# A change to a kernel

A Trainium2 kernel in raw Bass. Each change is traced through the code before it is run; then its result is given, and at the end why.

## The inputs

From the reference program:

~~~python
D_MODEL = 1024
BATCH = 1
SEQ = 512
DEPTH = 1
HEAD_DIM = 64
DIFF_HEADS = 4
DIFF_V_DIM = 2 * HEAD_DIM
DSA_HEADS = 4
DSA_LATENT = 128
DSA_V_DIM = 64
IDX_HEADS = 8
IDX_DIM = 32
DSA_TOPK_MAX = 256
MOBA_HEADS = 4
MOBA_BLOCK = 256
MOBA_TOPK_MAX = 3
N_BUCKETS = 32
MAX_DISTANCE = 128
N_BIAS_HEADS = DIFF_HEADS + DSA_HEADS + MOBA_HEADS
D_FF = 4 * D_MODEL
Q_BLOCK = 128
MOBA_Q_CHUNK = 32
EPS = 1e-6
A_Q = DIFF_HEADS * 2 * HEAD_DIM
A_K = DIFF_HEADS * 2 * HEAD_DIM
A_V = DIFF_HEADS * DIFF_V_DIM
B_Q = DSA_HEADS * DSA_LATENT
B_KV = DSA_LATENT
B_IQ = IDX_HEADS * IDX_DIM
B_IK = IDX_DIM
B_IW = IDX_HEADS
C_QKV = MOBA_HEADS * HEAD_DIM
G_COLS = 3 * D_MODEL
SPLIT_SIZES = (A_Q, A_K, A_V, B_Q, B_KV, B_IQ, B_IK, B_IW, C_QKV, C_QKV, C_QKV, G_COLS)
IN_COLS = A_Q + A_K + A_V + B_Q + B_KV + B_IQ + B_IK + B_IW + 3 * C_QKV + G_COLS
DEPTH_2 = 2
DEEPNORM_ALPHA = (2 * DEPTH_2) ** 0.25
DEEPNORM_BETA = (8 * DEPTH_2) ** -0.25
LN_EPS = 1e-5
CONV_CH = D_MODEL
def setup_inputs(seed=0):
    out = dict(first_inputs(seed))
    for name, value in second_inputs(seed + 1).items():
        if name != "x":
            out[name + "_2"] = value
    return out
def setup_inputs(seed=0):
    import zlib
    import numpy as np
    out = dict(_drawn_inputs(seed))
    spreads = {}
    factors = {'norm_mix': 4.771,
     'gate_b': 8.0,
     'diff_subln': 7.499,
     'dsa_kv_norm': 8.0,
     'norm_mlp': 3.163,
     'even_conv_b_2': 8.0,
     'even_conv_ln_g_2': 8.0,
     'even_conv_ln_b_2': 8.0,
     'even_ssm_conv_b_2': 8.0,
     'even_d_skip_2': 8.0,
     'even_ssm_norm_g_2': 8.0,
     'odd_head_norm_g_2': 8.0}
    for name, (base, spread) in spreads.items():
        noise = np.random.default_rng([zlib.crc32(name.encode()), seed]).standard_normal(out[name].shape)
        drawn = base * np.exp(spread * noise) if base else spread * noise
        out[name] = __import__('jax').numpy.asarray(drawn.astype(out[name].dtype))
    for name, factor in factors.items():
        out[name] = (out[name] * factor).astype(out[name].dtype)
    return out
~~~

## The kernel

This version passes the check below. Parts that the changes do not touch are left out, as marked.

~~~python
import math
from contextlib import ExitStack
import numpy as np
import concourse.bass as bass
from concourse import mybir
F32 = mybir.dt.float32
F32R = mybir.dt.float32r
ALU = mybir.AluOpType
ACT = mybir.ActivationFunctionType
AX = mybir.AxisListType
P = 128
D = 1024
S = 512
KC = D // P
NT = S // P
# ... lines 16 to 19 left out
IDX_HEADS = 8
IDX_DIM = 32
BUCKETS = 32
# ... lines 23 to 53 left out
ARENA = 25728
HALF = S // 2
HALVES = (slice(0, HALF), slice(HALF, S))
TAIL = LEAD = 3
Q_PLACES = {1: (2, 5, 8, 10), 2: (1, 3, 5, 8, 10)}
OUT_ORDER = [(t + j, half) for t in (0, 2) for half in range(2) for j in range(2)]
HALF_SHIFT = 16
SLOT_PITCH = KC * WC + P
O_PACKS = 12800
O_LEAD = 8192 + HALF_SHIFT
MOD_ROWS = (2, 3)
# ... lines 65 to 70 stand in the diff
    n = np.maximum(n, 0)
    nf = np.maximum(n, 1).astype(np.float32)
    half = BUCKETS // 2
    large = half + (np.log(nf / np.float32(half)) / np.float32(math.log(128 / half)) * np.float32(half)).astype(np.int32)
    return np.where(n < half, n, np.minimum(large, BUCKETS - 1))
def shape_constants():
    i = np.arange(P)
    ident = np.eye(P, dtype=np.float32)
# ... lines 79 to 83 left out
    square = np.concatenate([ident, upper, seg_mask, causal, again], axis=1)
    width = 640
    dist = (S - 1) - np.arange(width)
    onehot = np.zeros((BUCKETS + 1, width), np.float32)
    bucket = t5_bucket(dist)
    for m in range(width):
        onehot[bucket[m], m] = 1.0
    onehot[BUCKETS] = np.where(dist < 0, NEG, 0.0)
# ... lines 92 to 97 left out
        self.sem, self.name, self.known = sem, name, known
        self.count, self.marks = 0, {}
    def up(self, *mark, by=1):
        self.count += by
        if mark:
            self.marks[mark] = self.count
        return by
# ... lines 105 to 109 left out
    def wait_ge(self, progress, *mark):
        value = mark[0] if isinstance(mark[0], int) else progress.at(*mark)
        if value > self.seen.get(progress.name, 0):
            self.seen[progress.name] = value
            self.e.wait_ge(progress.sem, value)
class Ring:
    def __init__(self, name, bufs, rings, after=None):
        self.bufs, self.after, self.known = bufs, after, rings.known and rings.known[name]
        self.place, self.freed, self.n = {}, {}, 0
        self.holds, self.out, self.before = [None] * len(bufs), set(), {}
# ... lines 120 to 126 left out
        name, count = self.known["freed"][self.holds[i]]
# ... lines 128 to 134 left out
        name, count = self.known["freed"][key]
        return self.progress[name], count
    def hold(self, i, *key):
        progress, count = self.until(i)
        self.before[key] = progress.name, count
# ... lines 140 to 144 left out
        name, count = self.known["before"][key]
# ... lines 146 to 148 left out
    def take(self, *key):
        while self.n % len(self.bufs) in self.out:
            self.n += 1
        i = self.n % len(self.bufs)
        self.n += 1
        freed = self.until(i)
        self.holds[i], self.place[key] = key, i
        return self.bufs[i], freed
    def of(self, *key):
        return self.bufs[0 if self.known is None else self.known["place"][key]]
    def free(self, progress, *key):
        self.freed[key] = progress.name, progress.count
    def table(self):
# ... lines 162 to 169 left out
        self.split, self.first, self.final, self.pair, self.apart = split, first, final, pair, apart
# ... lines 171 to 187 left out
    plans = {"mod": [Unit("mod", 2 * k + h, [A["ada_w"][0][k * P:(k + 1) * P, h * D:(h + 1) * D]], split=False)
                     for k in range(KC) for h in (1, 0)]}
# ... lines 190 to 223 left out
        plans[name] = [b_gates[1 + j], next(rest)]
# ... lines 225 to 230 left out
        plans[stage] = units[:-TAIL]
# ... lines 232 to 342 left out
def program(nc, A, out, schedule):
    ctx = ExitStack()
    with ctx:
# ... lines 346 to 348 left out
        def signal(name):
            known = None if schedule is None else schedule["marks"][name]
            progresses[name] = Progress(ctx.enter_context(nc.semaphore("s_" + name)), name, known)
            return progresses[name]
        pe, act, dve, pool = (signal(n) for n in ("pe", "act", "dve", "pool"))
# ... lines 354 to 361 stand in the diff
        rings = Rings(progresses, schedule and schedule["rings"])
        plans, units, unit_of = plan(A)
        strips = nc.dram_tensor("strips", (12, COPIES, STRIP), F32, kind="Internal").ap()
        hT = sb("hT", [P, KC, S])
# ... lines 366 to 389 left out
        const = sb("const", [P, 3 * P + S])
        ones = sb("ones", [P, P])
        vec = sb("vec", [P, 6, P])
        stat = sb("stat", [P, 3, S])
        sq = sb("sq", [P, 2, S])
        eps_t = sb("eps", [P, 4])
        lamb = sb("lamb", [P, 3 * P])
        modc = sb("modc", [P, 7 * KC])
        soft = sb("soft", [P, 64])
        gates = sb("gates", [P, 2, S])
        gbh = sb("gbh", [P, 24])
        ident = const[:, 0:P]
# ... lines 402 to 405 left out
        def area(off, *shape, r=False):
            n = int(np.prod(shape))
            assert off + n <= ARENA, (off, shape)
            v = (arena_r if r else arena)[:, off:off + n]
            if len(shape) == 2:
                v = v.rearrange("p (a b) -> p a b", a=shape[0])
            if len(shape) == 3:
                v = v.rearrange("p (a b c) -> p a b c", a=shape[0], b=shape[1])
            return v, off + n
# ... lines 415 to 427 left out
        lin = Ring("lin", banks[0:4], rings)
# ... lines 429 to 431 left out
        att4 = Ring("att4", banks[4:8], rings)
        sq_rings = {}
        before = None
# ... lines 435 to 443 left out
        packs, _ = area(O_PACKS, 6, P)
# ... lines 445 to 464 left out
        def columns(name, m, k):
            n, at, _ = col[name]
# ... lines 467 to 491 left out
        bias, o = area(o, 12, S)
# ... lines 493 to 513 left out
        wuv = sq[:, 0, :].rearrange("p (a b) -> p a b", a=4)
        table = lamb[0:BUCKETS + 1, 0:12]
        onehot = ws[0:BUCKETS + 1, 0:2, :].rearrange("p a b -> p (a b)")[:, 0:640]
        strip = PT[0:12, 0:2, :].rearrange("p a b -> p (a b)")[:, 0:640]
# ... lines 518 to 520 left out
        lam = lamb[:, 96:100]
# ... lines 522 to 539 left out
        prm = lamb[:, P:P + 48].rearrange("p (a b) -> p a b", a=3)
# ... lines 541 to 589 left out
        gv, o = area(o, NT, D)
# ... lines 591 to 596 left out
        wg2, o = area(o, 512)
        again, _ = area(ARENA - S, S)
        KE = bcs
        gT, o = area(o, KC, S)
        dec, o = area(o, 4, 8)
        ATT = kend
        pairs = lambda a: a.rearrange("p (i j) s -> p i j s", j=2)
        gates_, exps, sums_, logs = (pairs(a) for a in (gT[:, 0:4, :], gT[:, 4:8, :], go[:, 0:4, :], go[:, 4:8, :]))
# ... lines 605 to 611 stand in the diff
        RESIDUAL = {"wo": "r0", ("ff2", 0): "r1"}
        DEEPNORM = {("out", 1): (1, 0), ("xo", 0): (1, 1), ("ff2", 1): (1, 2),
                    ("out", 2): (2, 0), ("xo", 1): (2, 1), ("ff2", 2): (2, 2)}
        stage_of = lambda u: RESIDUAL.get(u.name) or DEEPNORM[u.name]
        BLOCK_NORMS = tuple(DEEPNORM.values())
        def half_place(u, half):
            if u.apart:
                return lin if half == 0 or u.m == KC - 1 else att4, (*u.out, half), slice(0, HALF)
            return lin, u.out, HALVES[half]
        BEFORE = {(1, 1): (1, 0), (1, 2): (1, 1), (2, 0): (1, 2), (2, 1): (2, 0), (2, 2): (2, 1)}
        NORMED = {(1, 0): "X5", (1, 1): "X6", (1, 2): "X7", (2, 0): "X9", (2, 1): "X10"}
        acc_s, acc_q = stat[:, 0, :], stat[:, 1, :]
        squares_of = lambda st: conv_q if st == "conv" else acc_q
        conv_bank = [banks[3], banks[7]]
        mean, msq, rstd = (stat[:, j, :] for j in range(3))
        def unit_mark(name, m):
            return "unit", unit_of[name, m].n
# ... lines 629 to 662 left out
        assert sorted(v for ts in slot_taps.values() for v in ts) == [(m, t) for m in range(KC) for t in range(1, CONV_W)]
# ... lines 664 to 678 left out
        def sync_program(e):
            w = Once(e)
            e.dma_start(xin, A["x"][0].rearrange("(t p) n -> p t n", p=P)).then_inc(d_x.sem, d_x.up("x", by=16))
            w.wait_ge(pool, "packs zero")
            for name, _ in pack_lists[0]:
                n, at, rows = col[name]
                e.dma_start(packs[at:at + rows, n, :], pack_rows(name)).then_inc(d_pack[n].sem, d_pack[n].up("all", by=16))
            e.dma_start(lamb[0:BUCKETS, 0:12], A["rel_bias"]).then_inc(d_table.sem, d_table.up("table", by=16))
            e.dma_start(onehot, A["c_onehot"]).then_inc(d_onehot.sem, d_onehot.up("onehot", by=16))
            def late_loads():
                e.dma_start(const[:, P:], A["c_square"][:, P:3 * P + S]).then_inc(d_rest.sem, d_rest.up("rest", by=16))
                for n in (1, 2):
                    for name, _ in pack_lists[n]:
                        _, at, rows = col[name]
                        e.dma_start(packs[at:at + rows, n, :], pack_rows(name)).then_inc(d_pack[n].sem, d_pack[n].up("all", by=16))
                e.dma_start(packs[:, 3, :], conv_rows[0:P, :]).then_inc(d_pack[3].sem, d_pack[3].up("all", by=16))
                e.dma_start(packs[0:CONV_W * KC - P, 4, :], conv_rows[P:CONV_W * KC, :]).then_inc(
                    d_pack[4].sem, d_pack[4].up("all", by=16))
            for u in units:
                if u is plans["project"][2]:
                    late_loads()
                if u.raw == RAW_SLOTS:
                    w.wait_ge(pe, "unit", u.room.n)
                if u.raw_before:
# ... lines 703 to 707 left out
                    else:
                        w.wait_ge(pe, "unit", old.n)
                c = 0
                for d in u.dram:
                    dst = chunks(flat(u, 0), u.kc, u.cols)[:, :, c:c + d.shape[1]]
                    e.dma_start(dst, d.rearrange("(k p) n -> p k n", p=P)).then_inc(
# ... lines 714 to 722 stand in the diff
            w = Once(e)
            turning = []
            def flush():
                while turning:
# ... lines 727 to 731 left out
                    for j in range(u.tokens // P):
                        if u.name == "iw":
                            last = e.matmul(b[:, j * 8:(j + 1) * 8], g[0:8, j * P:(j + 1) * P], ident[0:8, 0:8],
                                            start=True, stop=True)
                        elif u.name == "dt":
                            last = e.transpose(b[:, j * 16:(j + 1) * 16], g[0:16, j * P:(j + 1) * P], ident[0:16, 0:16])
                        else:
                            last = e.transpose(b[:, j * P:(j + 1) * P], g[:, j * P:(j + 1) * P], ident)
# ... lines 740 to 754 left out
            def tail_products(u, half):
                b, hs = half_bank(u, half), HALVES[half]
                hi, lo = chunks(high_flat(u), u.kc, u.cols), chunks(flat(u, 1), u.kc, u.cols)
                if half and not u.apart:
                    w.wait_ge(dve, "h", stage_of(u), u.m, 0)
                for k in range(u.kc):
                    xh, xl = chunk_of(u, k)
                    w.wait_ge(act, "high", u.n, piece_of(u, k, HIGH_PIECE))
                    w.wait_ge(act, "xh", u.x, k)
                    e.matmul(b, hi[:, k, :], xh[:, hs], start=u.first and k == 0, stop=False)
                    w.wait_ge(dve, "xl", u.x, k)
                    e.matmul(b, hi[:, k, :], xl[:, hs], start=False, stop=False)
                    w.wait_ge(low_by[u.low], "low", u.n, piece_of(u, k, LOW_PIECE[u.low]))
                    last = e.matmul(b, lo[:, k, :], xh[:, hs], start=False, stop=u.final and k == u.kc - 1)
                last.then_inc(pe.sem, pe.up(*(("unit", u.n) if half else ("half", u.n))))
            def lead_products(us, half, sums=None, sums_at=4):
                hs = HALVES[half]
                outs = [(lin.of(*u.out) if half else bank_of(u))[:, hs] for u in us]
                for k in range(KC):
                    for u, b in zip(us, outs):
                        hi, lo = chunks(high_flat(u), u.kc, u.cols), chunks(flat(u, 1), u.kc, u.cols)
                        xh, _ = chunk_of(u, k)
# ... lines 777 to 786 left out
                for k, u, b in lows:
                    hi = chunks(high_flat(u), u.kc, u.cols)
                    _, xl = chunk_of(u, k)
# ... lines 790 to 792 left out
                        last.then_inc(pe.sem, pe.up("unit", u.n))
# ... lines 794 to 811 left out
            def half_norm(st, tail, lead=None):
                for u in tail:
                    tail_products(u, 0)
                tail_products(tail[0], 1)
                half_sums(st, 0)
                for u in tail[1:]:
                    tail_products(u, 1)
                if lead:
                    lead_products(lead, 0, lambda: half_sums(st, 1), 2)
                    lead_products(lead, 1)
                else:
                    half_sums(st, 1)
# ... lines 824 to 843 left out
                            last.then_inc(pe.sem, pe.up("unit", u.n))
# ... lines 845 to 950 left out
                    pe.sem, pe.up("strip", c0))
# ... lines 952 to 1031 left out
            def block_out(h):
                if h % 2 == 0:
                    _, freed = att_out.take("o", "c", h // 2)
# ... lines 1035 to 1049 left out
                    pe.sem, pe.up("wuv", g))
# ... lines 1051 to 1405 left out
            for k in range(KC):
                run((2, "norm", k))
            run((2, "kv"))
# ... lines 1409 to 1422 stand in the diff
            rounded = [0]
            att_now = [att]
            def copy(o, i, *mark, scale=1.0):
                return e.activation(o, i, ACT.Copy, scale=scale).then_inc(act.sem, act.up(*mark))
            def round_ahead(n):
                while rounded[0] <= split_to[n]:
                    u = units[rounded[0]]
                    rounded[0] += 1
                    if u.split:
                        w.wait_ge(d_raw[u.raw], "unit", u.n)
                        if u.room:
                            w.wait_ge(pe, "unit", u.room.n)
                        if u.high_before:
                            w.wait_ge(pe, "unit", u.high_before.n)
                        for i, s in pieces(u, HIGH_PIECE):
                            e.activation(high_flat(u)[:, s], flat(u, 0)[:, s], ACT.Copy).then_inc(
                                act.sem, act.up("high", u.n, i))
            def flush():
                while turned:
# ... lines 1442 to 1446 left out
                    if u.name == "iw":
                        copy(iw, b[:, 0:32].rearrange("p (a b) -> p a b", a=NT), "iw",
                             scale=IDX_HEADS ** -0.5 * IDX_DIM ** -0.5)
                    elif u.name == "dt":
                        copy(dt_, b[:, 0:64], "dt raw")
                    elif u.name == "cv":
                        w.wait_ge(pool, "cv zero")
                        for par in range(2):
                            h = slice(par * DH, (par + 1) * DH)
                            e.activation(cv[:, :, 2 * u.m + par, h], src[:, :, h], ACT.Copy).then_inc(
                                act.sem, act.up("stored", u.name, u.m))
                    else:
                        dst = {"av": av, "ov": gv}.get(u.name, vv)
                        e.activation(dst[:, :, cols], src, ACT.Copy).then_inc(act.sem, act.up("stored", u.name, u.m))
                    att_now[0].free(act, "turn", u.name, u.m)
            def high_part(o, i, source, k, *marks):
                for progress, *mark in marks:
                    w.wait_ge(progress, *mark)
                e.activation(o, i, ACT.Copy).then_inc(act.sem, act.up("xh", source, k))
# ... lines 1466 to 1468 left out
                    e.activation(acc_q, src, ACT.Square).then_inc(act.sem, act.up("sq", st, 0))
# ... lines 1470 to 1472 left out
                    e.activation(s, src, ACT.Square).then_inc(act.sem, act.up("sq", st, i))
# ... lines 1474 to 1480 left out
                e.activation(o, o, ACT.Exp, scale=-0.5).then_inc(act.sem, act.up("rstd", st))
            def square_half(u, half):
                st, hs = stage_of(u), HALVES[half]
                s, freed = sq_rings[st].take(st, u.m, half)
                w.wait_ge(*freed)
                w.wait_ge(dve, "h", st, u.m, half)
                e.activation(s[:, hs], hT[:, u.m, hs], ACT.Square).then_inc(act.sem, act.up("sq", st, u.m, half))
# ... lines 1488 to 1492 left out
                    e.activation(mean[:, hs], b, ACT.Copy, scale=1.0 / D).then_inc(act.sem, act.up("mean", st, half))
                    w.wait_ge(pe, "q", st, half)
                    e.activation(msq[:, hs], b, ACT.Square, scale=1.0 / D).then_inc(act.sem, act.up("msq", st, half))
# ... lines 1496 to 1509 left out
                e.activation(o, o, ACT.Exp, scale=-0.5).then_inc(act.sem, act.up("rstd", st, half))
            def half_norm(st, tail, lead, high):
                e.preload_act_table_set("natural_log")
                for u in tail:
                    round_ahead(u.n)
                    square_half(u, 0)
                square_half(tail[0], 1)
                moments(st, 0)
                root(st, 0)
                e.preload_act_table_set("natural_log")
                for k in range(2):
                    high(k, 0)
                square_half(tail[1], 1)
                for k in range(2, 4):
                    high(k, 0)
                square_half(tail[2], 1)
                at = 7 if lead else 5
                for k in range(4, at):
                    high(k, 0)
                moments(st, 1)
                if lead:
                    high(KC - 1, 0)
                root(st, 1)
                for k in range(at + (1 if lead else 0), KC):
                    high(k, 0)
                if lead:
                    round_ahead(lead[0].n)
                for k in range(KC):
                    high(k, 1)
# ... lines 1539 to 1547 left out
                e.activation(rstd, rstd, ACT.Exp, scale=-0.5).then_inc(act.sem, act.up("rstd", st))
# ... lines 1549 to 1657 left out
                e.activation(squares[:, k, :], hT[:, k, :], ACT.Square).then_inc(act.sem, act.up("sq", "mix", k))
# ... lines 1659 to 1824 left out
                        act.sem, act.up("sq", "conv", m))
# ... lines 1826 to 1884 left out
                e.activation(s, xbc[:, g * 4 + j, :], ACT.Square).then_inc(act.sem, act.up("sq", f"g{g}", j))
# ... lines 1886 to 1940 left out
            def conv_silu(k):
                w.wait_ge(dve, "norm", "conv", k)
                e.activation(conv[:, k, :], conv[:, k, :], ACT.Identity, bias=column("even_conv_ln_b_2", k)).then_inc(
# ... lines 1944 to 1947 left out
                e.activation(s, conv[:, k, :], ACT.Tanh, scale=0.5).then_inc(act.sem, act.up("u tanh", k))
            def conv_high(k):
                w.wait_ge(dve, "u", k)
                w.wait_ge(pe, *unit_mark("z", KC - 1))
                e.activation(XH[:, k, :], conv[:, k, :], ACT.Copy, scale=0.5).then_inc(act.sem, act.up("xh", "X4", k))
# ... lines 1953 to 1961 left out
            def ln_b(st, k):
                return column("ln_b_2", ((st[0] - 1) * 3 + st[1]) * 8 + k)
            def layer_high(st):
                def high(k, half):
                    hs = HALVES[half]
                    w.wait_ge(dve, "norm", st, k, half)
                    e.activation(XH[:, k, hs], hT[:, k, hs], ACT.Identity, bias=ln_b(st, k), scale=1.0).then_inc(
                        act.sem, high_done(NORMED[st], k, half))
                return high
            def layer_bias(st):
                def bias(k):
                    w.wait_ge(dve, "xl", NORMED[st], k)
                    e.activation(hT[:, k, :], hT[:, k, :], ACT.Identity, bias=ln_b(st, k)).then_inc(
                        act.sem, act.up("hb", st, k))
                return bias
            def layer_biases(st):
                def biases(n):
# ... lines 1979 to 1989 stand in the diff
                    row, freed = xa_ring[li].take(hd, qt)
                    st = st_ring.of("x", li, hd, qt)
                    b = att4.of("x", li, hd, qt)
                    w.wait_ge(*freed)
                    w.wait_ge(dve, "xmax", li, hd, qt)
                    e.activation(row, b[:, 0:MEM], ACT.Exp, bias=st[:, 1:2], scale=256 ** -0.5, accum_out=st[:, 2:3]).then_inc(
                        act.sem, act.up("xexp", li, hd, qt))
                    att4.free(act, "x", li, hd, qt)
                def cross_end(hd, qt):
                    if qt == 0:
                        _, freed = pt_ring[li].take(hd)
                        w.wait_ge(*freed)
                    w.wait_ge(pe, "xt", li, hd, qt)
                    copy(pt_ring[li].of(hd)[:, :, qt * P:(qt + 1) * P],
# ... lines 2004 to 2085 left out
            def head_root(ring, half):
                o = head_rstd[half]
                for j in range(2):
# ... lines 2089 to 2094 left out
                    e.activation(o[:, j, :], ring.of("gla q", t)[:, :], ACT.Ln, bias=eps_t[:, 1:2], scale=1.0 / 256).then_inc(
# ... lines 2096 to 2098 left out
                e.activation(o, o, ACT.Exp, scale=-0.5).then_inc(act.sem, act.up("gla rstd", half))
            def head_high(half):
                hs = HALVES[half]
                for k in range(KC):
                    w.wait_ge(dve, "gated", k, half)
                    w.wait_ge(pe, *unit_mark("og", KC - 1))
                    e.activation(XH[:, k, hs], gT[:, k, hs], ACT.Copy).then_inc(act.sem, high_done("X8", k, half))
# ... lines 2106 to 2117 left out
            e.preload_act_table_set("natural_log")
# ... lines 2119 to 2123 left out
            def mixer_high(k):
                w.wait_ge(dve, "norm", (2, 0), k)
                e.activation(XH[:, k, :], hT[:, k, :], ACT.Identity, bias=ln_b((2, 0), k), scale=1.0).then_inc(
                    act.sem, act.up("xh", "X9", k))
            for k in range(KC):
                if k:
                    mixer_high(k - 1)
                run((2, "norm", k))
            mixer_high(KC - 1)
            for n in range(3):
                layer_biases((2, 0))(n)
            run((2, "kv"))
# ... lines 2136 to 2147 stand in the diff
            att_now = [att]
            first_of = {}
            def lower_ahead(n):
                while lowered[0] <= split_to[n]:
                    u = units[lowered[0]]
                    lowered[0] += 1
                    if u.split and u.low == "dve":
                        w.wait_ge(d_raw[u.raw], "unit", u.n)
                        low, raw_, high = flat(u, 1), flat(u, 0), high_flat(u).bitcast(F32)
                        for i, s in pieces(u, LOW_PIECE["dve"]):
                            w.wait_ge(act, "high", u.n, (s.stop - 1) // HIGH_PIECE)
                            e.tensor_tensor(low[:, s], raw_[:, s], high[:, s], ALU.subtract).then_inc(
                                dve.sem, dve.up("low", u.n, i))
            def low_part(o, i, high, source, k):
                w.wait_ge(act, "xh", source, k)
                e.tensor_tensor(o, i, high.bitcast(F32), ALU.subtract).then_inc(dve.sem, dve.up("xl", source, k))
            def add_square(st, i):
                if i:
                    w.wait_ge(act, "sq", st, i)
                    if i > 1:
                        w.wait_ge(dve, "sumq", st, i - 1)
                    acc = squares_of(st)
                    e.tensor_tensor(acc, acc, sq_rings[st].of(st, i), ALU.add).then_inc(dve.sem, dve.up("sumq", st, i))
                    sq_rings[st].free(dve, st, i)
            def residual(u, half=None):
                name, m, st = u.name, u.m, stage_of(u)
                hs = slice(0, S) if half is None else HALVES[half]
                ring, key, cols = (lin, u.out, hs) if half is None else half_place(u, half)
                b, h = ring.of(*key)[:, cols], hT[:, m, hs]
                mark = ("h", st, m) if half is None else ("h", st, m, half)
                w.wait_ge(pe, *(("half", u.n) if half == 0 else ("unit", u.n)))
                if st == "r0":
                    w.wait_ge(dve, "mod", 23)
                    e.scalar_tensor_tensor(out=h, in0=b, scalar=gate(0, m), in1=h, op0=ALU.mult, op1=ALU.add).then_inc(
                        dve.sem, dve.up(*mark))
                elif st == "r1":
                    w.wait_ge(dve, "mod", 47)
                    e.scalar_tensor_tensor(out=h, in0=b, scalar=gate(1, m), in1=h, op0=ALU.mult, op1=ALU.add).then_inc(
                        dve.sem, dve.up(*mark))
                else:
                    if st in BEFORE:
                        w.wait_ge(act, "hb", BEFORE[st], m)
                    if name == ("out", 1):
                        w.wait_ge(dve, "yout", m)
                    e.scalar_tensor_tensor(out=h, in0=h, scalar=1.0 if name == ("out", 1) else ALPHA, in1=b,
                                           op0=ALU.mult, op1=ALU.add).then_inc(dve.sem, dve.up(*mark))
                if half != 0 or u.apart:
                    ring.free(dve, *key)
            def add_square_half(u, half):
                st, hs = stage_of(u), HALVES[half]
                w.wait_ge(act, "sq", st, u.m, half)
                w.wait_ge(dve, "sumq", st, u.m - 1, half) if u.m > KC - TAIL else w.wait_ge(dve, "sumq", st, u.m - 1)
                e.tensor_tensor(acc_q[:, hs], acc_q[:, hs], sq_rings[st].of(st, u.m, half)[:, hs], ALU.add).then_inc(
                    dve.sem, dve.up("sumq", st, u.m, half))
                sq_rings[st].free(dve, st, u.m, half)
            def half_norm(st, tail, lead, center, norm, low):
# ... lines 2204 to 2249 left out
                        dve.sem, dve.up("var", st, half))
# ... lines 2251 to 2382 left out
            e.memset(eps_t[:, 1:2], 1e-5).then_inc(dve.sem, dve.up("ones"))
# ... lines 2384 to 2432 left out
            def scaled(k):
# ... lines 2434 to 2437 left out
                    dve.sem, dve.up("scaled", 0, k))
# ... lines 2439 to 2457 left out
            e.tensor_scalar(lam[:, 2:3], lam[:, 2:3], -LAM_INIT, None, ALU.add).then_inc(dve.sem, dve.up("lam"))
# ... lines 2459 to 2647 left out
                                       op0=ALU.mult, op1=ALU.mult).then_inc(dve.sem, dve.up("scaled", 1, k, half))
# ... lines 2649 to 2751 left out
            def scan_mask(st):
                E1, DEC, _ = (sets[st % 2][:, j, :, :] for j in range(3))
# ... lines 2754 to 2765 left out
            def scan_decay(st):
                c, q4 = divmod(st, 4)
                DEC = sets[st % 2][:, 1, :, :]
# ... lines 2769 to 2896 left out
                e.tensor_scalar(mean, b1[:, :], 1.0 / D, None, ALU.mult).then_inc(dve.sem, dve.up("mean", st))
# ... lines 2898 to 2903 left out
                    dve.sem, dve.up("var", st))
                att_now[0].free(dve, "q", st)
                def center(k):
                    e.tensor_tensor(src(k), src(k), mean, ALU.subtract).then_inc(dve.sem, dve.up("centered", st, k))
# ... lines 2908 to 2913 left out
                        dve.sem, dve.up("norm", st, k))
# ... lines 2915 to 2937 left out
            def block_norm(st, tail, lead):
                def center(k, half):
                    hs = HALVES[half]
                    w.wait_ge(act, "mean", st, half)
                    e.tensor_tensor(hT[:, k, hs], hT[:, k, hs], mean[:, hs], ALU.subtract).then_inc(
                        dve.sem, dve.up("centered", st, k, half))
                def norm(k, half):
                    hs = HALVES[half]
                    w.wait_ge(act, "rstd", st, half)
                    w.wait_ge(dve, "centered", st, k, half)
                    e.scalar_tensor_tensor(out=hT[:, k, hs], in0=hT[:, k, hs], scalar=ln_column("ln_g_2", st, k), in1=rstd[:, hs],
                                           op0=ALU.mult, op1=ALU.mult).then_inc(dve.sem, dve.up("norm", st, k, half))
                    if half:
                        dve.marks["norm", st, k] = dve.count
                def low(k, half):
                    hs = HALVES[half]
                    w.wait_ge(act, "xh", NORMED[st], k, half)
                    w.wait_ge(dve, "norm", st, k, half)
                    e.scalar_tensor_tensor(out=XL[:, k, hs], in0=hT[:, k, hs], scalar=ln_column("ln_b_2", st, k),
                                           in1=XH[:, k, hs].bitcast(F32), op0=ALU.add, op1=ALU.subtract).then_inc(
                        dve.sem, low_done(NORMED[st], k, half))
                half_norm(st, tail, lead, center, norm, low)
# ... lines 2960 to 3136 left out
            def mixer_low(k):
                w.wait_ge(act, "xh", "X9", k)
                w.wait_ge(dve, "norm", (2, 0), k)
                e.scalar_tensor_tensor(out=XL[:, k, :], in0=hT[:, k, :], scalar=ln_column("ln_b_2", (2, 0), k),
                                       in1=XH[:, k, :].bitcast(F32), op0=ALU.add, op1=ALU.subtract).then_inc(
                    dve.sem, dve.up("xl", "X9", k))
            norm_of((2, 0), lambda k: hT[:, k, :], lambda k: ln_column("ln_g_2", (2, 0), k),
                    lambda k: run((2, "norm", k)), mixer_low)
# ... lines 3145 to 3157 stand in the diff
            def lower_ahead(n):
                while lowered[0] <= split_to[n]:
                    u = units[lowered[0]]
                    lowered[0] += 1
                    if u.split and u.low == "pool":
                        w.wait_ge(d_raw[u.raw], "unit", u.n)
                        low, raw_, high = flat(u, 1), flat(u, 0), high_flat(u).bitcast(F32)
                        for i, s in pieces(u, LOW_PIECE["pool"]):
                            w.wait_ge(act, "high", u.n, (s.stop - 1) // HIGH_PIECE)
                            e.tensor_tensor(low[:, s], raw_[:, s], high[:, s], ALU.subtract).then_inc(
                                pool.sem, pool.up("low", u.n, i))
            def add_input(st, i, src, *mark):
                if i:
# ... lines 3171 to 3173 left out
                    elif st in BEFORE:
                        w.wait_ge(dve, "norm", BEFORE[st], KC - 1)
                    else:
                        w.wait_ge(act, "sq", st, 0)
                    e.tensor_tensor(acc_s, src(0) if i == 1 else acc_s, src(i), ALU.add).then_inc(pool.sem, pool.up("sums", st, i))
            def add_input_half(u, half):
                st, hs = stage_of(u), HALVES[half]
                w.wait_ge(dve, "h", st, u.m, half)
                w.wait_ge(pool, "sums", st, u.m - 1, half) if u.m > KC - TAIL else w.wait_ge(pool, "sums", st, u.m - 1)
                e.tensor_tensor(acc_s[:, hs], acc_s[:, hs], hT[:, u.m, hs], ALU.add).then_inc(
                    pool.sem, pool.up("sums", st, u.m, half))
            def block_norm(st, tail):
                for u in tail[:2]:
                    lower_ahead(u.n)
                    add_input_half(u, 0)
                lower_ahead(tail[2].n)
                for u in tail[:2]:
                    add_input_half(u, 1)
# ... lines 3192 to 3224 left out
                d_lam.sem, d_lam.up("lam", by=16))
# ... lines 3226 to 3236 left out
            e.dma_start(strips, strip.unsqueeze(1).to_broadcast([12, COPIES, STRIP])).then_inc(d_strip.sem, d_strip.up("strip", by=16))
# ... lines 3238 to 3244 left out
                    d_bias.sem, d_bias.up("bias", h, by=16))
# ... lines 3246 to 3253 left out
                    d_wuv.sem, d_wuv.up("all", by=16))
# ... lines 3255 to 3270 left out
                e.dma_start(prm[:, j, :], A[name].to_broadcast([P, 16])).then_inc(d_prm.sem, d_prm.up("all", by=16))
# ... lines 3272 to 3292 left out
                            pool.sem, pool.up("sumq", "conv", m))
# ... lines 3294 to 3298 left out
            def scan_decay(st):
                c, q4 = divmod(st, 4)
                E1, _, CE = (sets[st % 2][:, j, :, :] for j in range(3))
# ... lines 3302 to 3309 left out
            def scan_inputs(c, g):
# ... lines 3311 to 3315 left out
                for par in range(2):
                    e.tensor_tensor(pair(XW)[:, g * 4:g * 4 + 4, par, :],
                                    pair(XP)[:, g * 4:g * 4 + 4, par, par * DH:(par + 1) * DH],
                                    dtec[:, g * 4:g * 4 + 4, par].unsqueeze(2).to_broadcast([P, 4, DH]), ALU.mult).then_inc(
# ... lines 3320 to 3329 left out
            for st in STEPS:
# ... lines 3331 to 3337 left out
                if st == STEPS[-4]:
                    lower_ahead(plans["scan", st + 1][0].n)
                run(("scan", st))
                conv_inputs("scan", st)
            def load_memory(li):
                e.dma_start(mem, A["mem_2"][0].rearrange("(t p) n -> p t n", p=P)).then_inc(d_mem[li].sem, d_mem[li].up("mem", by=16))
            w.wait_ge(pe, "y", STEPS[-1])
            load_memory(0)
            lower_ahead(plans["y lead"][0].n)
            for i, u in enumerate(out_items):
                if not isinstance(u, Step):
                    lower_ahead(u.n)
                conv_inputs("y out", i)
            conv_inputs("conv wait")
            def cross_attention(stage):
                for i in range(16):
                    run((stage, "att", i))
                run((stage, "o first"))
                run((stage, "o"))
                block_norm((stage, 1), plans[(stage, "o"), "tail"])
# ... lines 3358 to 3364 stand in the diff
            run((1, "q"))
            cross_attention(1)
            w.wait_ge(pe, *unit_mark(("ff2", 1), KC - 1))
            e.dma_start(again, A["c_square"][:, 3 * P + S:3 * P + 2 * S]).then_inc(d_again.sem, d_again.up("again", by=16))
            e.dma_start(wg2[0:GLA_RANK, :], A["odd_w_gate2_2"][0]).then_inc(d_wg2.sem, d_wg2.up("wg2", by=16))
# ... lines 3370 to 3392 left out
            run((2, "out first"))
            run((2, "out"))
            for k in range(KC):
                run((2, "norm", k))
# ... lines 3397 to 3402 stand in the diff
                sync_program(e)
            @block.scalar
            def _(e):
                scalar_program(e)
            @block.vector
            def _(e):
                vector_program(e)
            @block.gpsimd
            def _(e):
                gpsimd_program(e)
            @block.tensor
            def _(e):
                tensor_program(e)
        return {"marks": {n: p.marks for n, p in progresses.items()},
                "rings": {n: r.table() for n, r in rings.made.items()}}
_INS = ['x', 'c', 'rel_bias', 'ada_w', 'ada_b', 'norm_mix', 'w_in', 'gate_b', 'diff_lambda', 'diff_subln',
# ... lines 3419 to 3422 left out
        'odd_w_out_2', 'xa_w_q_2', 'xa_w_k_2', 'xa_w_v_2', 'xa_w_o_2', 'mlp_w1_2', 'mlp_w2_2', 'ln_g_2', 'ln_b_2']
def kernel(**inputs):
    import concourse.bacc as bacc
    from concourse.bass_utils import run_bass_kernel_spmd
    square, onehot = shape_constants()
    arrays = {f"in_{name}": np.ascontiguousarray(inputs[name]) for name in _INS}
    arrays["in_c_square"], arrays["in_c_onehot"] = square, onehot
    def described(schedule):
        nc = bacc.Bacc("TRN2", target_bir_lowering=False, num_devices=1)
        A = {key[3:]: nc.dram_tensor(key, a.shape, mybir.dt.from_np(a.dtype), kind="ExternalInput").ap()
             for key, a in arrays.items()}
        A["strip"] = nc.dram_tensor("strip", (12, 640), F32, kind="Internal").ap()
        out = nc.dram_tensor("out", (1, S, D), F32, kind="ExternalOutput").ap()
        return nc, program(nc, A, out, schedule)
    nc, _ = described(described(None)[1])
    r = run_bass_kernel_spmd(nc, [arrays], core_ids=[0])
    return r.results[0]["out"]
~~~

## The check

Each version is built for the chip and then run in the instruction-level simulator with its race detector on. The run must end, and the outputs must be finite and agree with the reference within bounds. A version can fail by a data race, a semaphore race, a deadlock, NaN or inf, wrong values, a read of memory that it has not written, or a refusal by the build. The simulator fills memory that was never written with NaN and refuses most reads of bytes that still belong to an earlier tile.

## Change 1, to the kernel above

~~~diff
--- before.py
+++ after.py
@@ -65,6 +65,7 @@
 ADA_PLACES = tuple(4864 + 1024 * j for j in range(7)) + tuple(14848 + 1024 * j for j in range(6))
 ADA_LATE = 40
 STEPS = range(16)
+SHARED_OUT = ((1, 0), (1, 1), (3, 0))
 XBC_ORDER = (0, 1, 2, 3, 8, 10, 4, 5, 6, 7, 9, 11)
 XBC_FIRST = 10
 def t5_bucket(n):
@@ -354,8 +355,8 @@
         low_by = {"dve": dve, "pool": pool}
         d_raw = [signal(f"raw{i}") for i in range(RAW_SLOTS + 1 + len(ADA_PLACES))]
         d_again, d_rest = signal("again"), signal("rest")
-        d_const, d_x, d_table, d_onehot, d_strip, d_lam, d_prm, d_wuv, d_wg2, d_out = (
-            signal(n) for n in ("const", "x", "table", "onehot", "strip", "lam", "prm", "wuv", "wg2", "out"))
+        d_const, d_x, d_table, d_onehot, d_strip, d_lam, d_prm, d_wuv, d_wg2, d_out, d_final = (
+            signal(n) for n in ("const", "x", "table", "onehot", "strip", "lam", "prm", "wuv", "wg2", "out", "final"))
         d_mem = [signal(f"mem{li}") for li in range(2)]
         d_pack = [signal(f"pack{n}") for n in range(5)]
         d_bias = signal("bias")
@@ -605,7 +606,17 @@
         grown, shrunk, to_end = gates_, exps, sums_
         head_sq = k_.rearrange("p h s -> p (h s)").rearrange("p (t v h s) -> p t v h s", t=2, v=2, h=GLA_HEADS)
         head_rstd = [sca[:, 0:2, :], KE[:, 0:2, :]]
-        ot, _ = area(0, NT, D)
+        ot, o = area(0, NT, D)
+        out_gain, o = area(o, D)
+        out_bias, _ = area(o, D)
+        soft_t = soft[:, 32:44].rearrange("p (a t) -> p a t", a=3)
+        token_mean, token_msq, token_rstd = (soft_t[:, j, :] for j in range(3))
+        ot_part = lambda t, half: ot[:, t, half * 512:(half + 1) * 512]
+        out_ring = lambda t, half: lin if (t, half) in ((0, 0), (1, 0), (0, 1), (3, 1)) else att4
+        out_by = lambda t, half: pool if (t, half) in SHARED_OUT else dve
+        LAST = (2, 2)
+        in_last = lambda half: slice(2 * half, 2 * half + 2)
+        last_tail = plans[(2, "ff2"), "tail"]
         copied = {"aq": aq, "ak": ak, "bq": bq, "iq": iq, "cq": cq, "ck": ck, ("mk", 0): kT, ("mk", 1): kT,
                   ("xq", 0): qT, ("xq", 1): qT, "oq": q_, "ok": k_}
         TURNED = ("av", "cv", "iw", "dt", ("mv", 0), ("mv", 1), "ov")
@@ -714,9 +725,8 @@
                         d_raw[u.raw].sem, d_raw[u.raw].up("unit", u.n, by=16))
                     c += d.shape[1]
             for t, half in OUT_ORDER:
-                w.wait_ge(act if t % 2 else dve, "out", t, half)
-                e.dma_start(out[0, t * P:(t + 1) * P, half * 512:(half + 1) * 512],
-                            ot[:, t, half * 512:(half + 1) * 512]).then_inc(d_out.sem, d_out.up("all", by=16))
+                w.wait_ge(out_by(t, half), "out", t, half)
+                e.dma_start(out[0, t * P:(t + 1) * P, half * 512:(half + 1) * 512], ot_part(t, half)).then_inc(d_out.sem, d_out.up("all", by=16))
             w.wait_ge(d_out, "all")
             w.wait_ge(d_strip, "strip")
         def tensor_program(e):
@@ -1409,14 +1419,50 @@
             flush()
             run((2, "q"))
             cross_attention(2)
-            half_norm((2, 2), plans[(2, "ff2"), "tail"])
-            for t, half in OUT_ORDER:
-                b, freed = att4.take("out", t, half)
+            def token_sums(half):
+                b, freed = att4.take("token m", half)
                 w.wait_ge(*freed)
-                w.wait_ge(act, "hb", (2, 2), half * 4 + 3, 2 * t // NT)
+                ts = [slice(t * P, (t + 1) * P) for t in (2 * half, 2 * half + 1)]
+                w.wait_ge(pool, "sums", LAST, KC - 2, half)
+                w.wait_ge(dve, "h", LAST, KC - 1, half)
+                for j in range(2):
+                    c = slice(j * P, (j + 1) * P)
+                    e.matmul(b[:, c], acc_s[:, ts[j]], ones[:, :], start=True, stop=False)
+                    last = e.matmul(b[:, c], hT[:, KC - 1, ts[j]], ones[:, :], start=False, stop=True)
+                last.then_inc(pe.sem, pe.up("token m", half))
+                b, freed = att4.take("token q", half)
+                w.wait_ge(*freed)
+                w.wait_ge(dve, "sumq", LAST, KC - 2, half)
+                w.wait_ge(act, "sq", LAST, KC - 1, half)
+                for j in range(2):
+                    c = slice(j * P, (j + 1) * P)
+                    e.matmul(b[:, c], acc_q[:, ts[j]], ones[:, :], start=True, stop=False)
+                    last = e.matmul(b[:, c], sq_rings[LAST].of(LAST, KC - 1, half)[:, ts[j]], ones[:, :], start=False, stop=True)
+                last.then_inc(pe.sem, pe.up("token q", half))
+                sq_rings[LAST].free(pe, LAST, KC - 1, half)
+            def turn_out(t, half):
+                b, freed = out_ring(t, half).take("out", t, half)
+                w.wait_ge(*freed)
                 for j in range(4):
-                    last = e.transpose(b[:, j * P:(j + 1) * P], hT[:, half * 4 + j, t * P:(t + 1) * P], ident)
+                    k = half * 4 + j
+                    w.wait_ge(dve, "h", LAST, k, *((t // 2,) if k >= KC - TAIL else ()))
+                    last = e.transpose(b[:, j * P:(j + 1) * P], hT[:, k, t * P:(t + 1) * P], ident)
                 last.then_inc(pe.sem, pe.up("out", t, half))
+            for u in last_tail:
+                tail_products(u, 0)
+            tail_products(last_tail[0], 1)
+            token_sums(0)
+            for t in range(2):
+                turn_out(t, 0)
+            tail_products(last_tail[1], 1)
+            for t in range(2):
+                turn_out(t, 1)
+            tail_products(last_tail[2], 1)
+            for t in range(2, NT):
+                turn_out(t, 0)
+            token_sums(1)
+            for t in range(2, NT):
+                turn_out(t, 1)
         def scalar_program(e):
             w = Once(e)
             turned = []
@@ -1979,11 +2025,6 @@
                     for k in ((0, 1, 2), (3, 4, 5), (6, 7))[n]:
                         layer_bias(st)(k)
                 return biases
-            def last_bias(k, half):
-                hs = HALVES[half]
-                w.wait_ge(dve, "norm", (2, 2), k, half)
-                e.activation(hT[:, k, hs], hT[:, k, hs], ACT.Identity, bias=ln_b((2, 2), k)).then_inc(
-                    act.sem, act.up("hb", (2, 2), k, half))
             def cross_attention(stage):
                 li = stage - 1
                 def cross_begin(hd, qt):
@@ -2136,12 +2177,40 @@
             flush()
             run((2, "q"))
             cross_attention(2)
-            half_norm((2, 2), plans[(2, "ff2"), "tail"], None, last_bias)
-            for t, half in OUT_ORDER:
-                if t % 2:
-                    w.wait_ge(pe, "out", t, half)
-                    copy(ot[:, t, half * 512:(half + 1) * 512], att4.of("out", t, half)[:, :], "out", t, half)
-                    att4.free(act, "out", t, half)
+            def token_moments(half):
+                b = att4.of("token m", half)[:, 0:2 * P].rearrange("p (t c) -> p t c", t=2)[:, :, 0]
+                w.wait_ge(pe, "token m", half)
+                e.activation(token_mean[:, in_last(half)], b, ACT.Copy, scale=-1.0 / D).then_inc(
+                    act.sem, act.up("token mean", half))
+                e.activation(token_msq[:, in_last(half)], b, ACT.Square, scale=1.0 / D).then_inc(
+                    act.sem, act.up("token msq", half))
+                att4.free(act, "token m", half)
+            def token_root(half):
+                o = token_rstd[:, in_last(half)]
+                w.wait_ge(dve, "token var", half)
+                e.activation(o, o, ACT.Ln, bias=eps_t[:, 1:2]).then_inc(act.sem, act.up())
+                w.wait_ge(act, act.count)
+                e.activation(o, o, ACT.Exp, scale=-0.5).then_inc(act.sem, act.up("token rstd", half))
+            def token_scaled(t, half):
+                w.wait_ge(dve, "out centered", t, half)
+                w.wait_ge(act, "token rstd", t // 2)
+                e.activation(ot_part(t, half), ot_part(t, half), ACT.Copy, scale=token_rstd[:, t:t + 1]).then_inc(
+                    act.sem, act.up("out scaled", t, half))
+            e.preload_act_table_set("natural_log")
+            for u in last_tail:
+                round_ahead(u.n)
+                square_half(u, 0)
+            square_half(last_tail[0], 1)
+            token_moments(0)
+            token_root(0)
+            e.preload_act_table_set("natural_log")
+            token_scaled(1, 0)
+            square_half(last_tail[1], 1)
+            token_scaled(1, 1)
+            square_half(last_tail[2], 1)
+            token_moments(1)
+            token_root(1)
+            token_scaled(3, 0)
         def vector_program(e):
             w = Once(e)
             lowered = [0]
@@ -3145,13 +3214,54 @@
             run((2, "kv"))
             run((2, "q"))
             cross_attention(2)
-            block_norm((2, 2), plans[(2, "ff2"), "tail"], None)
-            for t, half in OUT_ORDER:
-                if t % 2 == 0:
-                    w.wait_ge(pe, "out", t, half)
-                    e.tensor_copy(ot[:, t, half * 512:(half + 1) * 512], att4.of("out", t, half)[:, :]).then_inc(
-                        dve.sem, dve.up("out", t, half))
-                    att4.free(dve, "out", t, half)
+            def token_variance(half):
+                b = att4.of("token q", half)[:, 0:2 * P].rearrange("p (t c) -> p t c", t=2)[:, :, 0]
+                w.wait_ge(pe, "token q", half)
+                w.wait_ge(act, "token msq", half)
+                e.scalar_tensor_tensor(out=token_rstd[:, in_last(half)], in0=b, scalar=1.0 / D,
+                                       in1=token_msq[:, in_last(half)], op0=ALU.mult, op1=ALU.subtract).then_inc(
+                    dve.sem, dve.up("token var", half))
+                att4.free(dve, "token q", half)
+            def out_centered(t, half):
+                w.wait_ge(pe, "out", t, half)
+                w.wait_ge(act, "token mean", t // 2)
+                w.wait_ge(d_final, "final")
+                e.scalar_tensor_tensor(out=ot_part(t, half), in0=out_ring(t, half).of("out", t, half)[:, :],
+                                       scalar=token_mean[:, t:t + 1], in1=out_gain[:, half * 512:(half + 1) * 512],
+                                       op0=ALU.add, op1=ALU.mult).then_inc(dve.sem, dve.up("out centered", t, half))
+                out_ring(t, half).free(dve, "out", t, half)
+            def out_scaled(t, half):
+                w.wait_ge(act, "token rstd", t // 2)
+                w.wait_ge(dve, "out centered", t, half)
+                e.scalar_tensor_tensor(out=ot_part(t, half), in0=ot_part(t, half), scalar=token_rstd[:, t:t + 1],
+                                       in1=out_bias[:, half * 512:(half + 1) * 512], op0=ALU.mult, op1=ALU.add).then_inc(
+                    dve.sem, dve.up("out", t, half))
+            for u in last_tail[:2]:
+                lower_ahead(u.n)
+                residual(u, 0)
+                add_square_half(u, 0)
+            residual(last_tail[2], 0)
+            residual(last_tail[0], 1)
+            lower_ahead(last_tail[2].n)
+            add_square_half(last_tail[0], 1)
+            token_variance(0)
+            out_centered(1, 0)
+            out_centered(0, 0)
+            residual(last_tail[1], 1)
+            add_square_half(last_tail[1], 1)
+            out_scaled(0, 0)
+            out_centered(1, 1)
+            out_centered(0, 1)
+            residual(last_tail[2], 1)
+            out_scaled(0, 1)
+            out_centered(2, 0)
+            token_variance(1)
+            out_centered(3, 0)
+            out_centered(2, 1)
+            out_centered(3, 1)
+            out_scaled(2, 0)
+            out_scaled(2, 1)
+            out_scaled(3, 1)
         def gpsimd_program(e):
             w = Once(e)
             lowered = [0]
@@ -3358,7 +3468,13 @@
                 run(((stage, "ff1"), "lead"))
                 run((stage, "ff1"))
                 run((stage, "ff2"))
+                if stage == 2:
+                    load_final()
                 block_norm((stage, 2), plans[(stage, "ff2"), "tail"])
+            def load_final():
+                w.wait_ge(pe, "unit", [u.n for u in plans[2, "ff2"] if u.x == ("f", 2, 1)][-1])
+                for o, name in ((out_gain, "ln_g_2"), (out_bias, "ln_b_2")):
+                    e.dma_start(o, A[name][1, 2:3, :].to_broadcast([P, D])).then_inc(d_final.sem, d_final.up("final", by=16))
             run((1, "out"))
             block_norm((1, 0), plans[(1, "out"), "tail"])
             run(((1, "q"), "lead"))
@@ -3397,6 +3513,11 @@
             run((2, "kv"))
             run((2, "q"))
             cross_attention(2)
+            for t, half in SHARED_OUT:
+                w.wait_ge(act, "out scaled", t, half)
+                w.wait_ge(d_final, "final")
+                e.tensor_tensor(ot_part(t, half), ot_part(t, half), out_bias[:, half * 512:(half + 1) * 512], ALU.add).then_inc(
+                    pool.sem, pool.up("out", t, half))
         with nc.Block() as block:
             @block.sync
             def _(e):
~~~

### Trace

1. Hunks, in order.
- `SHARED_OUT` names three output pieces that Pool finishes.
- `d_final` is one more semaphore.
- `out_gain` and `out_bias` are arena columns 4096..5120 and 5120..6144, behind `ot` (0..4096). `soft_t` is `soft[:, 32:44]`. `out_ring` and `out_by` route the eight pieces.
- SP waits through `out_by`.
- PE replaces `half_norm` for (2,2) with `token_sums`, `turn_out` and a written-out order.
- ACT loses `last_bias` and gains `token_moments`, `token_root` and `token_scaled`.
- DVE gains `token_variance`, `out_centered` and `out_scaled`.
- Pool gains `load_final` and three adds.

2. Space and names. 4096 + 1024 + 1024 = 6144, under ARENA 25728. `soft` has 64 columns and 32:44 gives 12 = 3 × 4. No new SBUF tensor appears. One semaphore more is small against the 256 on the core, of which some are reserved. `load_final` is defined after `cross_attention`, but is called only when stage == 2, so the name exists by then.

3. The algebra. Previously hT was normalised in place and then transposed. Now raw hT is transposed. The `token m` matmul computes `acc_s[:, ts].T @ ones`, which gives per-token sums on partitions, repeated over 128 columns. `acc_s` holds m = 0..6 (wait on "sums" KC - 2) and the second matmul adds hT of m = 7. Squares: `acc_q` through m = 6, plus the sq-ring tile of m = 7. Mean is stored as -sum/D; variance is q/D minus (sum/D)²; rstd is exp(-0.5·ln(var + 1e-5)). The output is (x - mean)·gain·rstd + bias. Index [1, 2] equals the flattened ((2-1)·3+2) used by `ln_b`. The values agree.

4. PSUM flags. In `token_sums` each j has start=True, stop=False and then start=False, stop=True. The second group's start clears the bank's bits only after the first group has ended, and its data stays. Do j = 0 and j = 1 interleave? No, the loop closes each before the next. `[:, 0:2 * P]` read at column 0 of each block gives columns 0 and 128, both written.

5. Statistics storage. `mean` and `msq` alias `acc_s` and `acc_q`. Would writing half-0 statistics damage half 1? The new ones go to `soft_t`, so the accumulators are untouched. The other uses of `soft` are left out. Cross-attention's rows end before PE's "token m", which ACT awaits before its first write there.

6. Output pieces. DVE marks "out" for (0,0), (0,1), (2,0), (2,1), (3,1). Pool marks (1,0), (1,1), (3,0). That is eight, each agreeing with `out_by`. ACT scales exactly Pool's three.

7. Bank rings, supposing ff2's m = 4..7 each hold one lin bank to the end. out(0,0) needs m4's bank, freed by a full residual. out(1,0) needs m5's, freed by `residual(last_tail[0], 1)`. out(0,1) needs m6's, freed by `residual(last_tail[1], 1)`, and PE issues it after that unit's half 1. out(3,1) needs m7's, freed by `residual(last_tail[2], 1)`. If the units are `apart` instead, halves are freed individually and earlier, with half 1 of m5 and m6 in att4; frees still precede in DVE order.
att4 sequence: m0, q0, o11, o20, then o30 on m0's bank (freed by ACT in `token_moments(0)`), m1 on q0's (freed by `token_variance(0)`), q1 on o11's (freed by `out_centered(1, 1)`), o21 on o20's (freed by `out_centered(2, 0)`, ahead of `token_variance(1)`). No cycle.

8. Engine order, by hand.
- First trips: DVE does residual and square half 0 of m5 and m6, then residual of m7 half 0 and m5 half 1. PE runs three half-0 products, m5 half 1, then `token_sums(0)`. Pool's "sums" (6,0) needs only h (6,0). ACT squares (5,0), (6,0), (7,0), (5,1), takes moments, and waits on "token var" 0, which DVE issues after `add_square_half(last_tail[0], 1)`, whose square ACT has already issued.
- Middle: ACT's `token_scaled(1, 0)` waits for DVE's `out_centered(1, 0)`, which needs PE out(1,0) and the mean. DVE then does residual (6,1); its square add waits for ACT's `square_half(last_tail[1], 1)`, next on ACT. `token_scaled(1, 1)` needs `out_centered(1, 1)`, and DVE reaches it before residual (7,1). ACT then squares (7,1).
- Last: `token_sums(1)` needs sums (6,1), h (7,1), sumq (6,1), sq (7,1), all issued earlier. DVE waits token q 1 and token msq 1. ACT roots, then scales (3,0), centred by DVE right after the variance. All advance.

9. Could DVE stall at `residual(last_tail[2], 0)` because `lower_ahead(last_tail[2].n)` comes later? The product of m7 half 0 needs its low part if `u.low` is "dve". `lower_ahead` runs to `split_to[n]`, a look-ahead bound, so the call for m6 may cover m7. The values of `split_to` are left out, so no fault is shown.

10. sq ring. ACT takes in the order (5,0), (6,0), (7,0), (5,1), (6,1), (7,1). With even two buffers, (6,1) would need (7,0), freed by PE in `token_sums(0)`, and ACT is past `token_moments(0)` by then. The key `LAST, KC - 1, half` matches the take.

11. Transposes against residual writes. `turn_out(t, half)` for k ≥ 5 waits h with half t // 2; for k < 5 the full h. t = 0, 1 read tokens 0..255 while half 1 writes 256..511. Disjoint, and nothing rewrites hT now.

12. Arena reuse. `ot` is now written while half-1 products of m6 and m7 still run, and gain and bias land earlier still. Does either overlay a live MLP operand? `load_final` waits for the last unit in `plans[2, "ff2"]` with `u.x == ("f", 2, 1)`. D_FF = 4096 makes four groups of eight chunks, high plus low 8192 columns each; three groups fit in 25728 beside XH/XL, and the tail is on group 3. The placement lines are left out, but the named group is likely the last to use arena 0..6144. DVE's ot writes also follow `d_final`, hence that PE unit.

13. `d_final`. Two DMAs of 16 each share it; the mark is overwritten to 32. The skill's DMA page warns about intermediate values on a shared semaphore; only the total 32 is awaited, so both have landed.

14. Same-engine reads. Ln to Exp is guarded by `w.wait_ge(act, act.count)`. `token_scaled` waits "token rstd" before using it as a pointer scale. `out_scaled` waits both "out centered" and "token rstd". Pool waits "out scaled", which follows DVE's write.

15. Legality. Each new `scalar_tensor_tensor` has at most one PSUM input. Pool touches only SBUF. ACT.Copy with a [P,1] scale fits the skill's account of ACTIVATE, which takes per-partition pointer scales. fp32 PSUM reads with step 128 are aligned.

16. Weighing. No printed line fails. The riskiest access is the early write into arena 0..6144; the wait on the last ("f", 2, 1) unit closes it as far as the printed lines reach. Second is the look-ahead of step 9. The forecast is a pass.

Verdict before the run: it passes the check (chance of passing: 77 in 100).

### Result

The version passed the check. It also gave the right result on a Trainium2 chip.

## Why change 1 passed

A near version failed with a data race:

~~~text
PsumBankConflict: PSUM bank conflict (core 0): Activation READ(ps7) and the earlier PE WRITE(ps7) both use PSUM bank 7, partitions 0-31, and nothing orders them: the earlier instruction is PE instruction #12614 and engine Activation is only synchronized with PE instructions through #12610.
Prior Instruction I-26505 :  PE Matmult out=[dt.float32@ps7_set+384:[[512, 128], [1, 128]]] in=[dt.float32@ones_set:[[128, 128], [1, 128]], dt.float32@sq_set+128:[[1024, 128], [1, 128]]] start_tensor_calc=False stop_tensor_calc=True tile_size=(128, 128) tile_position=(0, 0)  update:S[s_pe]++1
[cut]
~~~

From that version to this one (the hunks that bear on the fault; one other is left out):

~~~diff
--- before.py
+++ after.py
@@ -1421,5 +1421,5 @@
             cross_attention(2)
             def token_sums(half):
-                b, freed = att4.take("token", half)
+                b, freed = att4.take("token m", half)
                 w.wait_ge(*freed)
                 ts = [slice(t * P, (t + 1) * P) for t in (2 * half, 2 * half + 1)]
@@ -1427,12 +1427,14 @@
                 w.wait_ge(dve, "h", LAST, KC - 1, half)
                 for j in range(2):
-                    c = slice(2 * j * P, (2 * j + 1) * P)
+                    c = slice(j * P, (j + 1) * P)
                     e.matmul(b[:, c], acc_s[:, ts[j]], ones[:, :], start=True, stop=False)
                     last = e.matmul(b[:, c], hT[:, KC - 1, ts[j]], ones[:, :], start=False, stop=True)
                 last.then_inc(pe.sem, pe.up("token m", half))
+                b, freed = att4.take("token q", half)
+                w.wait_ge(*freed)
                 w.wait_ge(dve, "sumq", LAST, KC - 2, half)
                 w.wait_ge(act, "sq", LAST, KC - 1, half)
                 for j in range(2):
-                    c = slice((2 * j + 1) * P, (2 * j + 2) * P)
+                    c = slice(j * P, (j + 1) * P)
                     e.matmul(b[:, c], acc_q[:, ts[j]], ones[:, :], start=True, stop=False)
                     last = e.matmul(b[:, c], sq_rings[LAST].of(LAST, KC - 1, half)[:, ts[j]], ones[:, :], start=False, stop=True)
@@ -2177,11 +2179,11 @@
             cross_attention(2)
             def token_moments(half):
-                b = att4.of("token", half).rearrange("p (t w c) -> p t w c", t=2, w=2)
+                b = att4.of("token m", half)[:, 0:2 * P].rearrange("p (t c) -> p t c", t=2)[:, :, 0]
                 w.wait_ge(pe, "token m", half)
-                e.activation(token_mean[:, in_last(half)], b[:, :, 0, 0], ACT.Copy, scale=-1.0 / D).then_inc(
+                e.activation(token_mean[:, in_last(half)], b, ACT.Copy, scale=-1.0 / D).then_inc(
                     act.sem, act.up("token mean", half))
-                e.activation(token_msq[:, in_last(half)], b[:, :, 0, 0], ACT.Square, scale=1.0 / D).then_inc(
+                e.activation(token_msq[:, in_last(half)], b, ACT.Square, scale=1.0 / D).then_inc(
                     act.sem, act.up("token msq", half))
-                att4.free(act, "token", half)
+                att4.free(act, "token m", half)
             def token_root(half):
                 o = token_rstd[:, in_last(half)]
@@ -3214,11 +3216,11 @@
             cross_attention(2)
             def token_variance(half):
-                b = att4.of("token", half).rearrange("p (t w c) -> p t w c", t=2, w=2)
+                b = att4.of("token q", half)[:, 0:2 * P].rearrange("p (t c) -> p t c", t=2)[:, :, 0]
                 w.wait_ge(pe, "token q", half)
                 w.wait_ge(act, "token msq", half)
-                e.scalar_tensor_tensor(out=token_rstd[:, in_last(half)], in0=b[:, :, 1, 0], scalar=1.0 / D,
+                e.scalar_tensor_tensor(out=token_rstd[:, in_last(half)], in0=b, scalar=1.0 / D,
                                        in1=token_msq[:, in_last(half)], op0=ALU.mult, op1=ALU.subtract).then_inc(
                     dve.sem, dve.up("token var", half))
-                att4.free(dve, "token", half)
+                att4.free(dve, "token q", half)
             def out_centered(t, half):
                 w.wait_ge(pe, "out", t, half)
~~~

The tightest place is `token_sums(half)`. ACT's `token_moments` reads the sums after waiting only for `"token m"`, while PE goes straight on to the four squares matmuls. What keeps this right is `b, freed = att4.take("token q", half)` with its wait: the squares go to another bank, so ACT's two reads of the m bank meet no PE write.

The near version took one `"token"` bank for both and interleaved the column blocks. Its message fits exactly. The PE write is at `ps7_set+384`, the squares block for j = 1, reading `sq_set+128`, so half 0. ACT was synchronized through #12610, and the write is #12614, the fourth matmul later, the last of the squares. The columns were disjoint, yet the bank and quadrant were shared.

The deciding rule is in the message (same bank, partitions 0-31, nothing orders them) and in the Trainium skill's PSUM page: two engines must be kept apart by bank and quadrant, not by address. The later bank reuse is ordered by `att4.free(act, "token m", half)` and `att4.free(dve, "token q", half)`. On DVE, `token_variance` waits for `"token q"`, after the last squares matmul.

The trace in hindsight. Step 7 comes nearest: it walks m0 and q0 as separate att4 banks and names who frees each. It tests for a cycle, and never asks whether ACT's read of m0 overlaps PE's squares writes, which was the live risk.

Step 8 is false where it says Pool's sums (6,0) "needs only h (6,0)": `add_input_half` also waits for `"sums"` of m = 5, half 0. The order still advances.

Steps 5, 7, 9 and 12 rest on left-out lines: the users of `soft`, whether tail units are `apart`, `split_to`, and the MLP placement. The passing run showed no fault from any of them; it does not confirm the assumed layout.

To carry over. When one PE sequence fills a PSUM bank in two parts and another engine is released after the first part, check that the second part goes to another bank or quadrant, or waits for that reader; disjoint columns do not separate them.
